# A change to a kernel

A Trainium2 kernel in Tile for eight cores. Each change is traced through the code before it is run; then its result is given, and at the end why.

## The inputs

From the reference program:

~~~python
D_MODEL = 1024
BATCH = 1
SEQ = 1024
DEPTH = 1
CHUNK = 64
Q_BLOCK = 128
SGU_CHUNK = 128
HEAD_DIM = 64
D_ATTN = D_MODEL // 2
N_ATTN_HEADS = D_ATTN // HEAD_DIM
D_SGU = D_MODEL // 2
SGU_GROUP_DIM = 64
N_SGU_GROUPS = D_SGU // SGU_GROUP_DIM
D_MIX = D_ATTN + D_SGU
D_IN = 3 * D_ATTN + N_ATTN_HEADS + 2 * D_SGU
D_FF = -(-8 * D_MODEL // (3 * 256)) * 256
EPS = 1e-6
D_MIX_2 = D_MODEL
SC_WIDTH = D_MIX_2 // 4
SC_GROUPS = 4
SC_KERNEL = 3
GDN_WIDTH = D_MIX_2 // 2
GDN_HEADS = 4
GDN_HEAD_DIM = GDN_WIDTH // GDN_HEADS
GDN_CONV = 4
GDN_CHUNK = 64
SB_WIDTH = D_MIX_2 - SC_WIDTH - GDN_WIDTH
SB_HEADS = 4
SB_HEAD_DIM = SB_WIDTH // SB_HEADS
SB_BLOCK = 128
D_FF_2 = 256 * ((8 * D_MODEL // 3 + 255) // 256)
FFN_CONV = 3
NORM_EPS = 1e-6
SPLIT_SIZES = (SC_WIDTH, SC_WIDTH, SC_WIDTH,
               GDN_WIDTH, GDN_WIDTH, GDN_WIDTH, GDN_WIDTH, GDN_HEADS, GDN_HEADS,
               SB_WIDTH, SB_WIDTH, SB_WIDTH)
_drawn_inputs = setup_float32
def setup_float32(seed=0):
    out = dict(first_inputs(seed))
    for name, value in second_inputs(seed + 1).items():
        if name != "x":
            out[name + "_2"] = value
    return out
def setup_float32(seed=0):
    import zlib
    import numpy as np
    out = dict(_drawn_inputs(seed))
    spreads = {}
    factors = {'sgu_ln_g': 3.972,
     'sgu_ln_b': 8.0,
     'w_gdn_norm_2': 8.0,
     'w_norm_ffn_2': 4.312,
     'w_norm_final_2': 2.784}
    for name, (base, spread) in spreads.items():
        noise = np.random.default_rng([zlib.crc32(name.encode()), seed]).standard_normal(out[name].shape)
        drawn = base * np.exp(spread * noise) if base else spread * noise
        out[name] = __import__('jax').numpy.asarray(drawn.astype(out[name].dtype))
    for name, factor in factors.items():
        out[name] = (out[name] * factor).astype(out[name].dtype)
    return out
def setup_inputs():
    return {k: jnp.asarray(v).astype(jnp.bfloat16) for k, v in setup_float32(0).items()}
~~~

## The kernel

This version passes the check below. Parts that the changes do not touch are left out, as marked.

~~~python
import numpy as np
import ml_dtypes
from concourse.libnrt import PhysicalAddress, get_dma_mask_from_physical, logical_to_physical_core_id
from concourse import mybir
import concourse.bass as bass
AF = mybir.ActivationFunctionType
ALU = mybir.AluOpType
AX = mybir.AxisListType
BF = mybir.dt.bfloat16
F32 = mybir.dt.float32
G = [list(range(8))]
NEG = -1.0e30
EPS = 1e-6
FF = 352
FT = [(0, 128), (128, 128), (256, 96)]
DBG = None
def input_shard_spec():
    c8 = ("core_a", "core_b", "hbm")
    return {"w_down": (None, c8, None), "w_ffn_down_2": (None, c8, None)}
def _consts():
    i = np.arange(128)
    r, c = i[:, None], i[None, :]
# ... lines 23 to 35 left out
    def um(m):
        return ((p64 // (2 * m) == f64 // (2 * m)) & (f64 % (2 * m) >= m) & (p64 % (2 * m) < m)).astype(np.float32)
# ... lines 38 to 51 left out
        for par in range(2):
# ... lines 53 to 59 left out
    return cb, cf, sm.astype(ml_dtypes.bfloat16), fl
def bc(ap, shape):
    return ap.to_broadcast(shape)
def kernel(tc, ins, outs):
    nc = tc.nc
    V, S, T, GP, SY = nc.vector, nc.scalar, nc.tensor, nc.gpsimd, nc.sync
    out = outs[0]
    dbg_list = DBG
    def dbg(name, ap):
        if dbg_list is None:
            return
        d = nc.dram_tensor("dbg_" + name, list(ap.shape), ap.dtype)
        SY.dma_start(out=d[:], in_=ap)
        dbg_list.append("dbg_" + name)
# ... lines 74 to 96 left out
    with es:
# ... lines 98 to 102 left out
        def pt(shape, dt=F32, tag="A"):
            return ps.tile(shape, dt, name="ps" + tag, tag=tag, bufs=5 if tag == "A" else 3)
        pool = es.enter_context(ExitStack())
        b1 = pool.enter_context(tc.sbuf_pool(name="b1", bufs=1, reuse_waits="tile"))
        cb = cp.tile([128, cb_np.shape[1]], BF, name="cb")
# ... lines 108 to 116 left out
        UM = cb[:, 1024:1408].rearrange("p (l f) -> p l f", l=6)
        R1 = b1.tile([32, 128], BF, name="R1")
        RT1 = cp.tile([128, 32], F32, name="RT1")
        S.dma_start(out=R1[0:8, :], in_=ins["mix_norm_g"][0].rearrange("(k p) -> k p", p=128))
        SY.dma_start(out=R1[8:16, :], in_=ins["out_norm_g"][0].rearrange("(k p) -> k p", p=128))
        S.dma_start(out=R1[16:24, :], in_=ins["ffn_norm_g"][0].rearrange("(k p) -> k p", p=128))
        SY.dma_start(out=R1[24:32, :], in_=ins["b_s"][0])
        g_mix, g_out, g_ffn, bsT = RT1[:, 0:8], RT1[:, 8:16], RT1[:, 16:24], RT1[:, 24:32]
        xT = ap_.tile([128, 8, 1024], BF, name="xT", tag="A16a")
        wall = b1.tile([128, 8, 193], BF, name="wall")
# ... lines 127 to 132 left out
        sel = b1.tile([16, 8, 128], BF, name="sel")
        SY.dma_start(out=sel[:], in_=sel_d[:, :, :])
        cf = cp.tile([128, cf_np.shape[1]], F32, name="cf")
        SY.dma_start(out=cf[:], in_=cf_d[:, :])
        epsb = cp.tile([128, 1], F32, name="epsb")
        V.memset(epsb[:], EPS)
        def bcast(name, ap, n, pl=cp, eng=GP):
            t = pl.tile([128, n], BF, name=name)
            eng.dma_start(out=t[:], in_=ap.partition_broadcast(128))
            return t
# ... lines 143 to 152 left out
        wz = wp.tile([128, 8, 1024], BF, name="wz", tag="W16a")
        SY.dma_start(out=wz[:, :, 512:1024], in_=w_in[:, :, 2056:2568])
        SY.dma_start(out=wz[:, :, 0:512], in_=w_in[:, :, 1544:2056])
        wsT = b1.tile([128, 8, 128], BF, name="wsT")
# ... lines 157 to 160 left out
        xown = b1.tile([128, 1024], BF, name="xown")
        SY.dma_start(out=xown[:], in_=x[bass.ds(pid * 128, 128), :])
        wo = wp.tile([128, 8, 1024], BF, name="wo", tag="W16b")
        SY.dma_start(out=wo[:], in_=w_out)
        wgu = wp.tile([128, 8, 2 * FF], BF, name="wgu", tag="W11")
        SY.dma_start(out=wgu[:, :, 0:FF], in_=w_gu[:, :, bass.ds(pid * FF, FF)])
        SY.dma_start(out=wgu[:, :, FF:2 * FF], in_=w_gu[:, :, bass.ds(pid * FF + 2816, FF)])
        wd = wp.tile([128, 3, 1024], BF, name="wd", tag="W6")
        for i, (o, n) in enumerate(FT):
            SY.dma_start(out=wd[0:n, i, :], in_=w_dn[o:o + n, :])
        RT = cp.tile([128, 64], F32, name="RT")
# ... lines 172 to 177 left out
        smk = cp.tile([128, 4, 128], BF, name="smk")
        SY.dma_start(out=smk[:], in_=sm_d[bass.ds(pid, 1)].squeeze(0))
        flg = cp.tile([128, 8], F32, name="flg")
        SY.dma_start(out=flg[:], in_=fl_d[bass.ds(pid, 1)].squeeze(0))
        hs = pid // 2
        wm = wp.tile([128, 8, 1152], BF, name="wm", tag="W16a")
        wgz = wm[:, :, 640:1152]
        def ldm(dst, off, n, after=None):
            if after is not None:
                GP.tensor_copy(wm[0:1, 0, dst:dst + 1], after)
            SY.dma_start(out=wm[:, :, dst:dst + n], in_=w_mi[:, :, bass.ds(off, n)])
        V.memset(wm[:, :, 512:544], 0.0)
        wab = cp.tile([128, 8, 8], BF, name="wab")
        wo2 = wp.tile([128, 8, 1024], BF, name="wo2", tag="W16b")
        wgu2 = wp.tile([128, 8, 2 * FF], BF, name="wgu2", tag="W11")
        wd2 = wp.tile([128, 3, 1024], BF, name="wd2", tag="W6")
        def rstd_small(ss, n, D, name):
            v = rot.tile([128, n], F32, name="rsv" + name)
            V.tensor_scalar(out=v[:], in0=ss, scalar1=1.0 / D, scalar2=EPS, op0=ALU.mult, op1=ALU.add)
            r = rot.tile([128, n], F32, name="rsr" + name)
            GP.tensor_tensor(out=r[:], in0=v[:], in1=nhalf[:, 0:n], op=ALU.pow)
            return r
        junk = cp.tile([128, 1024], BF, name="junk")
        epsq = cp.tile([128, 11], F32, name="epsq")
# ... lines 202 to 204 left out
        class RowNorm:
            def __init__(self, name, n):
                self.name, self.n = name, n
                self.parts = rot.tile([128, n], F32, name="sqp" + name)
                self.mean = rot.tile([128, 1], F32, name="sqm" + name)
            def add(self, src, i):
                w = src.shape[-1]
                S.activation(out=junk[:, 0:w], in_=src, func=AF.Square, scale=1.0 / 32, accum_out=self.parts[:, i:i + 1])
            def pow(self, src):
                r = rot.tile([128, 1], F32, name="rsr" + self.name)
                GP.tensor_tensor(out=r[:], in0=src, in1=nhalf[:, 0:1], op=ALU.pow)
                return r
            def rstd(self):
                V.tensor_tensor_reduce(out=self.parts[:], in0=self.parts[:], in1={2: epsq[:, 0:2], 3: epsq[:, 8:11], 5: epsq[:, 2:7]}[self.n], scale=1.0, scalar=0.0, op0=ALU.add, op1=ALU.add, accum_out=self.mean[:])
                return self.pow(self.mean[:])
        def warm(n):
            p = pt([128, 512], tag="B")
            for _ in range(n):
                T.matmul(p[:], lhsT=ident, rhs=cb[:, 0:512], start=True, stop=True)
        def norm_ag(xf, r, gcol, name, w0, w1, inside=False):
            xn = rot.tile([128, 1024], BF, name="xn", bufs=1)
            def scaled(i):
                c = slice(i * 256, (i + 1) * 256)
                V.tensor_scalar(out=xn[:, c], in0=xf[:, c], scalar1=r, scalar2=None, op0=ALU.mult)
# ... lines 229 to 235 left out
            for i in range(4):
                own.append(rot.tile([128, 2, 128], BF, name="xnp%d" % i))
                got.append(ap_.tile([128, 8, 2, 128], BF, name="xg%s%d" % (name, i), tag="xg%d" % i))
# ... lines 239 to 255 left out
        def gmm(p, w, c0, n, got, h, ks):
            for k in ks:
                T.matmul(p[0:n, :], lhsT=w[:, k, c0:c0 + n], rhs=got[k // 2][:, 4 * h:4 * h + 4, k % 2, :], start=(k == 0), stop=(k == 7))
        def a2a(dst, src):
            with tc.collective(replica_groups=G, shared_outs=[dst], sems=1) as cc:
                (s,) = cc.sems
                n = cc.remote_dma_broadcast_einops(dst, src, remote_sem=s, rearrange="R p S f -> S p R f")
                cc.wait_inc(s, n, acquire=[dst])
        PEE, ACTE = mybir.EngineType.PE, mybir.EngineType.Activation
        DVEE = mybir.EngineType.DVE
# ... lines 266 to 276 left out
        def warm0(n):
            for _ in range(n):
                T.matmul(pw_[:], lhsT=ident, rhs=cb[:, 0:256], start=True, stop=True)
# ... lines 280 to 282 left out
        for k in range(8):
            sq = b1.tile([128, 1024], BF, name="sq", bufs=4)
# ... lines 285 to 294 left out
            def squares(sq, k):
                for t in range(8):
                    T.matmul(pcl[:, t:t + 1], lhsT=sq[:, t * 128:(t + 1) * 128], rhs=onesb[:, 0:1], start=(k == 1 and t == 0), stop=(k == 7 and t == 7))
                for h in range(2):
                    T.matmul(pss[h][:], lhsT=onesb, rhs=sq[:, h * 512:(h + 1) * 512], start=(k == 1), stop=(k == 7))
# ... lines 300 to 306 left out
        xo = b1.tile([128, 8, 128], BF, name="xo")
        GP.tensor_tensor(out=xo[:], in0=xT[:, :, bass.ds(pidg * 128, 128)], in1=bc(g_mix.unsqueeze(2), [128, 8, 128]), op=ALU.mult)
        R = b1.tile([64, 128], BF, name="R")
        V.memset(R[:], 0.0)
        def row(i, n, ap):
            SY.dma_start(out=R[i:i + n, 0:ap.shape[-1]], in_=ap)
# ... lines 313 to 325 left out
        def zproj(h):
            pz[h] = pt([128, 512], tag="B" if h else "A")
            for k in range(8):
                if k in ((2, 4) if h else (4,)):
                    yield
                T.matmul(pz[h][:], lhsT=xo[:, k, :], rhs=wz[:, k, h * 512:(h + 1) * 512], start=(k == 0), stop=(k == 7))
        rt = b1.tile([128, 8], F32, name="rt")
        S.activation(out=rt[:], in_=pcl[:], func=AF.Ln, scale=1.0 / 1024, bias=epsb[:])
        S.activation(out=rt[:], in_=rt[:], func=AF.Exp, scale=-0.5)
        rbc = b1.tile([128, 1024], F32, name="rbc")
        def rows(h, step):
            sl_ = slice(h * 512, (h + 1) * 512)
            if step == 0:
                S.activation(out=rbc[:, sl_], in_=pss[h][:], func=AF.Ln, scale=1.0 / 1024, bias=epsb[:])
            else:
                S.activation(out=rbc[:, sl_], in_=rbc[:, sl_], func=AF.Exp, scale=-0.5)
        qT = b1.tile([65, 1024], BF, name="qT", tag="t2b")
        kT = b1.tile([65, 1024], BF, name="kT", tag="t2c")
        GP.memset(kT[64:65, :], -1.0)
        flog = b1.tile([128, 8], F32, name="flog")
        for hh in range(2):
            V.tensor_tensor(out=flog[:, hh * 4:hh * 4 + 4].unsqueeze(2), in0=pvf[hh][:, :, 64:65], in1=rt[:, hh * 4:hh * 4 + 4].unsqueeze(2), op=ALU.mult)
        V.tensor_scalar(out=flog[:], in0=flog[:], scalar1=bfv[:], scalar2=None, op0=ALU.add)
        fa = b1.tile([128, 8], F32, name="fa")
        V.scalar_tensor_tensor(out=fa[:], in0=flog[:], scalar=-1.0, in1=flog[:], op0=ALU.mult, op1=ALU.min)
        rows(0, 0)
        S.activation(out=fa[:], in_=fa[:], func=AF.Exp)
        S.activation(out=fa[:], in_=fa[:], func=AF.Ln, bias=1.0)
        rows(0, 1)
        lf = b1.tile([128, 8], F32, name="lf")
        V.scalar_tensor_tensor(out=lf[:], in0=flog[:], scalar=0.0, in1=fa[:], op0=ALU.min, op1=ALU.subtract)
        lfi = b1.tile([128, 8], F32, name="lfi")
        V.tensor_tensor_scan(out=lfi[:], data0=onesf[:, 0:8], data1=lf[:], initial=0.0, op0=ALU.mult, op1=ALU.add)
        V.tensor_tensor(out=lfi[:], in0=lfi[:], in1=lf[:], op=ALU.subtract)
# ... lines 360 to 365 left out
        V.scalar_tensor_tensor(out=qT[0:64, sl0], in0=pqk[0][0:64, :], scalar=0.125, in1=rbc[0:64, sl0], op0=ALU.mult, op1=ALU.mult)
        cneg = b1.tile([128, 8], F32, name="cneg")
        V.tensor_scalar(out=cneg[:], in0=pc[:], scalar1=-1.0, scalar2=None, op0=ALU.mult)
        chl = b1.tile([128, 2, 8], BF, name="chl")
        V.tensor_copy(chl[:, 0, :], cneg[:])
        V.tensor_tensor(out=chl[:, 1, :], in0=cneg[:], in1=chl[:, 0, :], op=ALU.subtract)
        V.tensor_tensor(out=kT[0:64, sl0], in0=pqk[0][64:128, :], in1=rbc[64:128, sl0], op=ALU.mult)
        rows(1, 0)
        rows(1, 1)
        cbc = b1.tile([128, 1024], F32, name="cbc", tag="f4")
        rto = b1.tile([128, 1], F32, name="rto")
# ... lines 377 to 379 left out
        cT = b1.tile([16, 128], BF, name="cT")
        S.activation(out=cT[:], in_=pct[:], func=AF.Copy)
        next(z1)
        z0 = zproj(0)
        vaug = b1.tile([128, 8, 65], BF, name="vaug")
# ... lines 385 to 387 left out
        def cbcast(h):
            pb = pt([128, 512])
            for t in range(4):
                T.matmul(pb[:, t * 128:(t + 1) * 128], lhsT=sel[:, 4 * h + t, :], rhs=cT[:], start=True, stop=True)
            S.activation(out=cbc[:, h * 512:(h + 1) * 512], in_=pb[:], func=AF.Copy)
        def drain(g):
            for _ in g:
                pass
        mb = b1.tile([128, 8], BF, name="mb")
        mx = b1.tile([128, 16], F32, name="mx")
# ... lines 398 to 412 left out
        def mrow(ts):
            p = pt([1, len(ts), 128], tag="B")
            for i, t in enumerate(ts):
                T.matmul(p[:, i, :], lhsT=mb[:, t:t + 1], rhs=ident, start=True, stop=True)
            S.activation(out=qT[64:65, ts[0] * 128:(ts[-1] + 1) * 128], in_=p[:].rearrange("a t n -> a (t n)"), func=AF.Copy)
        PTt = [ap_.tile([128, 2, 1024], BF, name="PT%d" % i, tag="xg%d" % i) for i in range(4)]
        asend = b1.tile([128, 8, 64], BF, name="asend")
        def probs(h, j):
            q0 = max(j, 4 * h)
            nq = (4 * h + 4 - q0) * 128
            c0 = q0 * 128
            pq = pt([128, 512])
            T.matmul(pq[:, 0:nq], lhsT=kT[:, j * 128:(j + 1) * 128], rhs=qT[:, c0:c0 + nq], start=True, stop=q0 != j)
            if q0 == j:
                T.matmul(pq[:, 0:128], lhsT=ident, rhs=cmaskT, start=False, stop=True)
            S.activation(out=PTt[j // 2][:, j % 2, c0:c0 + nq], in_=pq[:, 0:nq], func=AF.Exp, bias=cneg[:, j:j + 1])
        po = {}
        def attend(t):
            if t % 4 == 0:
                po[t // 4] = pt([128, 4, 65])
            for j in range(t + 1):
                T.matmul(po[t // 4][:, t % 4, :], lhsT=PTt[j // 2][:, j % 2, t * 128:(t + 1) * 128], rhs=vaug[:, j, :], start=(j == 0), stop=(j == t))
        def attended(h):
            rc = rot.tile([128, 4, 1], F32, name="rc")
            V.reciprocal(rc[:], po[h][:, :, 64:65])
            V.tensor_tensor(out=asend[:, 4 * h:4 * h + 4, :], in0=po[h][:, :, 0:64], in1=bc(rc[:], [128, 4, 64]), op=ALU.mult)
        zu = b1.tile([128, 512], BF, name="zu")
        zv = b1.tile([128, 512], F32, name="zv")
        def gelu():
            S.activation(out=zv[:], in_=pz[1][:], func=AF.Gelu, scale=rto[:])
            S.activation(out=zu[:], in_=pz[0][:], func=AF.Gelu, scale=rto[:])
        sg = b1.tile([128, 512], F32, name="sg")
        mgs = b1.tile([128, 512], BF, name="mgs")
        mTs = b1.tile([128, 4, 128], BF, name="mTs")
        def sgu():
            st6 = b1.tile([128, 6], F32, name="st6")
            V.bn_stats(out=st6[:], in_=zv[:])
            mv = b1.tile([128, 2], F32, name="mv")
# ... lines 451 to 453 left out
            zn = b1.tile([128, 512], BF, name="zn")
# ... lines 455 to 463 left out
            ss = b1.tile([128, 1], F32, name="ssg")
# ... lines 465 to 474 left out
        x1 = cp.tile([128, 1024], F32, name="x1", tag="xa")
        def sgu_out():
            hp = []
            for h in range(2):
                hp.append(pt([128, 512], tag="B"))
                for k in range(4):
                    T.matmul(hp[h][:], lhsT=mTs[:, k, :], rhs=wo[:, 4 + k, h * 512:(h + 1) * 512], start=(k == 0), stop=(k == 3))
                yield
            for h in range(2):
                V.tensor_tensor(out=x1[:, h * 512:(h + 1) * 512], in0=hp[h][:], in1=xown[:, h * 512:(h + 1) * 512], op=ALU.add)
# ... lines 485 to 490 left out
        V.scalar_tensor_tensor(out=qT[0:64, sl1], in0=pqk[1][0:64, :], scalar=0.125, in1=rbc[0:64, sl1], op0=ALU.mult, op1=ALU.mult)
        V.tensor_tensor(out=kT[0:64, sl1], in0=pqk[1][64:128, :], in1=rbc[64:128, sl1], op=ALU.mult)
# ... lines 493 to 529 left out
        arecv = b1.tile([128, 8, 64], BF, name="arecv")
# ... lines 531 to 540 left out
        ssa = b1.tile([128, 1], F32, name="ssa")
        S.activation(out=junk[:, 512:1024], in_=af, func=AF.Square, accum_out=ssa[:])
# ... lines 543 to 546 left out
        mTa = b1.tile([128, 4, 128], BF, name="mTa")
        next(so)
        nf1 = RowNorm("f1", 3)
        V.tensor_tensor(out=mTa[:], in0=pp[:], in1=bc(g_out[:, 0:4].unsqueeze(2), [128, 4, 128]), op=ALU.mult)
# ... lines 551 to 562 left out
        CW = (256, 256, 256, 128, 128)
        CO = (0, 256, 512, 768, 896)
        def down_reduce(bF, hT, wd, res, name, tag, piece, at, first=()):
            x2 = cp.tile([128, 1024], F32, name=name, tag=tag)
            ys = [bF.tile([128, 8, w], BF, name="ys%d" % c) for c, w in enumerate(CW)]
            yr = [ap_.tile([128, 8, 256], BF, name="yr%d" % c, tag="yr%d" % c) for c in range(4)]
            ins_ = [yr[0], yr[1], yr[2], yr[3][:, 0:4, :], yr[3][:, 4:8, :]]
            ins_ = [y[:] if c < 3 else y.rearrange("p a (b f) -> p (a b) f", b=2) for c, y in enumerate(ins_)]
            def mm(c, t0):
                w = CW[c]
                nt = 512 // w
                p = pt([128, nt, w])
                for t in range(nt):
                    for i, (o, n) in enumerate(FT):
                        T.matmul(p[:, t, :], lhsT=hT[0:n, i, (t0 + t) * 128:(t0 + t + 1) * 128], rhs=wd[0:n, i, CO[c]:CO[c] + w], start=(i == 0), stop=(i == 2))
                S.activation(out=ys[c][:, t0:t0 + nt, :], in_=p[:], func=AF.Copy)
# ... lines 579 to 586 left out
                def wait(c):
                    cc.wait_inc(cc.sems[c], ns[c], acquire=[ins_[c]])
# ... lines 589 to 645 left out
        hT = bF.tile([128, 3, 1024], BF, name="hT")
        def evac1(h, i, pg, pu):
            n = FT[i][1]
            sgt = rot.tile([128, 512], BF, name="sgt")
            S.activation(out=sgt[0:n, :], in_=pg[0:n, :], func=AF.Silu)
            V.tensor_tensor(out=hT[0:n, i, h * 512:(h + 1) * 512], in0=sgt[0:n, :], in1=pu[0:n, :], op=ALU.mult)
        gate_up(wgu, got, evac1)
        nf, nm = RowNorm("fn", 5), RowNorm("m2", 5)
        y2 = bF.tile([128, 1024], F32, name="y2")
        def piece1(x, c):
            sl = slice(CO[c], CO[c] + CW[c])
            V.tensor_tensor(out=y2[:, sl], in0=x[:, sl], in1=fg[:, sl], op=ALU.mult)
            def squares():
                nf.add(x[:, sl], c)
                nm.add(y2[:, sl], c)
            return squares
        x2, es_ = down_reduce(bF, hT, wd, x1, "x2", "xb", piece1, (3, 0))
        m2 = rot.tile([128, 2], F32, name="m2")
        my = rot.tile([128, 1], F32, name="my")
        V.tensor_tensor_reduce(out=nf.parts[:], in0=nf.parts[:], in1=epsq[:, 2:7], scale=1.0, scalar=0.0, op0=ALU.add, op1=ALU.add, accum_out=m2[:, 0:1])
        V.tensor_reduce(out=my[:], in_=nm.parts[:], axis=AX.X, op=ALU.add)
        V.scalar_tensor_tensor(out=m2[:, 1:2], in0=m2[:, 0:1], scalar=EPS, in1=my[:], op0=ALU.mult, op1=ALU.add)
        rr = rot.tile([128, 2], F32, name="rr")
        GP.tensor_tensor(out=rr[:], in0=m2[:], in1=nhalf[:, 0:2], op=ALU.pow)
        r, rb = rr[:, 0:1], rr[:, 1:2]
        own, got = norm_ag(y2, rr[:, 1:2], g_mix2, "m2", 8, 0, True)
# ... lines 672 to 678 left out
        x3 = cp.tile([128, 1024], F32, name="x3", tag="xa")
        S.activation(out=x3[:], in_=y2[:], func=AF.Copy, scale=r)
        dbg("x3", x3[:])
        pool.close()
# ... lines 683 to 685 left out
        PEE, ACTE = mybir.EngineType.PE, mybir.EngineType.Activation
        es2 = ExitStack()
        es2.enter_context(tc.manual_schedule(engines={ACTE, PEE}))
        def drain(g):
            for _ in g:
                pass
        def gen(f, *a):
            f(*a)
            yield
# ... lines 695 to 697 left out
        gz = b2.tile([128, 512], BF, name="gz")
# ... lines 699 to 702 left out
        def acc_step(kp):
            for p, c0, h in zip(accs, (128, 128, 256, 256), (0, 1, 0, 1)):
                gmm(p, wm, c0, 128, got, h, (2 * kp, 2 * kp + 1))
        ab = b2.tile([128, 8], F32, name="ab")
        nab = b2.tile([128, 8], F32, name="nab")
        nea = b2.tile([128, 4], F32, name="nea")
        S.preload_act_table_set("natural_log_exp_and_others")
        S.activation(out=nea[:], in_=alog[:], func=AF.Exp)
        V.tensor_tensor(out=ab[:, 0:4], in0=pab[:, 0:4], in1=dtb[:], op=ALU.add)
        V.tensor_scalar(out=ab[:, 4:8], in0=pab[:, 4:8], scalar1=-1.0, scalar2=None, op0=ALU.mult)
        V.scalar_tensor_tensor(out=nab[:], in0=ab[:], scalar=-1.0, in1=ab[:], op0=ALU.mult, op1=ALU.min)
        S.activation(out=nab[:], in_=nab[:], func=AF.Exp)
        S.activation(out=nab[:], in_=nab[:], func=AF.Ln, bias=1.0)
        V.scalar_tensor_tensor(out=ab[:], in0=ab[:], scalar=0.0, in1=nab[:], op0=ALU.max, op1=ALU.add)
        gg = b2.tile([128, 4], F32, name="gg")
        V.scalar_tensor_tensor(out=gg[:], in0=ab[:, 0:4], scalar=-1.0, in1=nea[:], op0=ALU.mult, op1=ALU.mult)
# ... lines 719 to 722 left out
        gcs = b2.tile([128, 4, 4], F32, name="gcs")
        V.tensor_copy(gcs[:], pgc[:])
        gc, gl = gcs[:, 0, :], gcs[:, 1, :]
        rv = b2.tile([128, 4, 2], F32, name="rv")
        V.tensor_copy(rv[:, :, 0], gc)
        V.tensor_tensor(out=rv[:, :, 1], in0=gc, in1=ab[:, 4:8], op=ALU.subtract)
        dx = b2.tile([128, 4, 2, 64], F32, name="dx", tag="f2")
        V.tensor_tensor(out=dx[:], in0=bc(id64f.unsqueeze(1).unsqueeze(1), [128, 4, 2, 64]), in1=bc(rv[:].unsqueeze(3), [128, 4, 2, 64]), op=ALU.mult)
        acc_step(1)
        pE = pt([128, 4, 2, 64], tag="B")
        T.matmul(pE[:], lhsT=ident, rhs=bc(maskAU.unsqueeze(1), [128, 4, 2, 64]), start=True, stop=False)
        T.matmul(pE[:], lhsT=bdf, rhs=dx[:], start=False, stop=True)
        gsnd = b2.tile([128, 8, 134], F32, name="gsnd", tag="gx")
        grcv = b2.tile([128, 8, 134], F32, name="grcv")
        gs4 = gsnd[:].rearrange("p (h two) f -> p h two f", two=2)
        pre = b2.tile([128, 4, 6], F32, name="pre")
        V.tensor_copy(pre[:, :, 0], rv[:, :, 1])
        V.tensor_tensor(out=pre[:, :, 1], in0=gl, in1=gc, op=ALU.subtract)
        V.tensor_scalar(out=pre[:, :, 2], in0=ab[:, 4:8], scalar1=-1.0, scalar2=None, op0=ALU.mult)
        V.tensor_copy(pre[:, :, 3], gc)
        V.tensor_copy(pre[:, :, 4:6], gcs[:, 2:4, :].rearrange("p i h -> p h i"))
        Ex = b2.tile([128, 4, 2, 64], F32, name="Ex", tag="EL")
        V.tensor_tensor(out=Ex[:], in0=pE[:], in1=bc(gc.unsqueeze(2).unsqueeze(3), [128, 4, 2, 64]), op=ALU.subtract)
        for d in range(2):
            S.activation(out=gs4[:, :, d, 128:134], in_=pre[:], func=AF.Exp)
            S.activation(out=gs4[:, :, d, 0:128], in_=Ex[:].rearrange("p h k f -> p h (k f)"), func=AF.Exp)
        a2a(grcv[:], gsnd[:])
        S.activation(out=gz[:], in_=pz[:], func=AF.Silu)
        GP.tensor_tensor(out=gz[:].rearrange("p (h d) -> p h d", h=4), in0=gz[:].rearrange("p (h d) -> p h d", h=4),
                         in1=bc(wgn[:].unsqueeze(1), [128, 4, 128]), op=ALU.mult)
        EA, EU = grcv[:, :, 0:64], grcv[:, :, 64:128]
        def sE(i):
            return grcv[:, :, 128 + i]
        def egl(h, t):
            return grcv[:, t, 132 + h:133 + h]
        dgw = b2.tile([128, 12, 128], BF, name="dgw")
        for i in range(12):
            V.tensor_scalar(out=dgw[:, i, :], in0=ident, scalar1=RT[:, 16 + i:17 + i], scalar2=None, op0=ALU.mult)
        dgs = b2.tile([64, 3, 32], BF, name="dgs")
        for i in range(3):
            V.tensor_scalar(out=dgs[32:64, i, :], in0=cb[32:64, 32:64], scalar1=RT[32:64, 28 + i:29 + i], scalar2=None, op0=ALU.mult)
        cq = b2.tile([128, 1027], BF, name="cq", tag="g1")
        ck = b2.tile([128, 1027], BF, name="ck", tag="g2")
        cv = b2.tile([128, 1027], BF, name="cv")
        gvc = b2.tile([64, 1024], BF, name="gvc")
        sT = b2.tile([128, 1024], BF, name="sT")
        scb = b2.tile([128, 1024], BF, name="scb")
        pr = b2.tile([64, 1026], BF, name="pr")
# ... lines 771 to 773 left out
        uz = b2.tile([128, 2, 8, 64], BF, name="uz")
        GP.memset(uz[:], 0.0)
        def sl(h):
            return slice(h * 512, (h + 1) * 512)
        def slc(h):
            return slice(3 + h * 512, 3 + (h + 1) * 512)
        def evac(eng, dst, src):
            if eng is S:
                S.activation(out=dst, in_=src, func=AF.Copy)
            else:
                eng.tensor_copy(dst, src)
        def proj(c0, h, eng, dst):
            p = pt([128, 512], tag="B")
            for k in range(0, 8, 2):
                if k:
                    yield
                gmm(p, wm, c0, 128, got, h, (k, k + 1))
            evac(eng, dst, p[:])
            yield
        qk = b2.tile([128, 2, 1024], BF, name="qk", tag="qk")
        def conv(src, dst, w0, n, h, tag):
            p = pt([128, 512], tag=tag)
            for i in range(4):
                if i == 2:
                    yield
                T.matmul(p[0:n, :], lhsT=dgw[0:n, w0 + i, 0:n], rhs=src[0:n, h * 512 + i:h * 512 + i + 512], start=(i == 0), stop=(i == 3))
            S.activation(out=dst, in_=p[0:n, :], func=AF.Silu)
            yield
        Um = [ap_.tile([128, 6, 4, 64], BF, name="Um%d" % h, tag="yr%d" % h) for h in range(2)]
        kbd = ap_.tile([128, 2, 8, 128], BF, name="kbd", tag="yr2")
        kbg, kdec = kbd[:, 0], kbd[:, 1]
        AMt = ap_.tile([128, 4, 4, 128], BF, name="AMt", tag="yr3")
        AM = [[AMt[:, 2 * hf + h] for h in range(2)] for hf in range(2)]
        vb = b2.tile([128, 8, 64], BF, name="vb")
        svt = b2.tile([128, 8, 64], BF, name="svt")
        AT = b2.tile([128, 8, 64], BF, name="AT")
        ks = b2.tile([128, 4, 8], F32, name="ks")
        qs2 = b2.tile([128, 3, 8], F32, name="qs2")
        Xs, Zs = [None, None], [None, None]
        idb = bc(id64b.unsqueeze(1), [128, 4, 64])
        def blk(hf):
            return [(t, h, slice(64 * h, 64 * h + 64)) for t in range(4) for h in range(2)]
        def half(hf):
            return slice(4 * hf, 4 * hf + 4)
        pls, pkks = [None, None], [None, None]
        def norms(hf):
            sq = r2.tile([128, 512], BF, name="sq2")
            V.tensor_tensor(out=sq[:], in0=qk[:, 1, sl(hf)], in1=qk[:, 1, sl(hf)], op=ALU.mult)
            pkks[hf] = pt([128, 4, 64], tag="A")
            for t, h, hp in blk(hf):
                c0 = (4 * hf + t) * 128 + h * 64
                T.matmul(pkks[hf][hp, t, :], lhsT=qk[:, 1, c0:c0 + 64], rhs=qk[:, 1, c0:c0 + 64], start=True, stop=True)
            pls[hf] = pt([128, 4], tag="A")
            for t in range(4):
                T.matmul(pls[hf][:, t:t + 1], lhsT=sq[:, t * 128:(t + 1) * 128], rhs=onesb[:, 0:1], start=True, stop=True)
        def lower(hf):
            ts_ = half(hf)
            U1 = r2.tile([128, 4, 64], F32, name="U1")
            V.tensor_tensor(out=U1[:], in0=EU[:, ts_, :], in1=pkks[hf][:], op=ALU.mult)
            V.tensor_scalar(out=ks[:, 0, ts_], in0=pls[hf][:], scalar1=EPS, scalar2=None, op0=ALU.add)
            V.reciprocal(ks[:, 1, ts_], ks[:, 0, ts_])
            Ub = r2.tile([128, 4, 64], BF, name="Ub")
            V.tensor_tensor(out=Ub[:], in0=U1[:], in1=bc(ks[:, 1, ts_].unsqueeze(2), [128, 4, 64]), op=ALU.mult)
            for l0, l1, eng in ((0, 1, V), (1, 2, V), (2, 6, GP)):
                n = l1 - l0
                eng.tensor_tensor(out=Um[hf][:, l0:l1], in0=bc(Ub[:].unsqueeze(1), [128, n, 4, 64]), in1=bc(UM[:, l0:l1, :].unsqueeze(2), [128, n, 4, 64]), op=ALU.mult)
        def start(hf):
            pX = pt([128, 4, 64], tag="A")
            for t, h, hp in blk(hf):
                T.matmul(pX[hp, t, :], lhsT=Um[hf][hp, 0, t, :], rhs=id64b[hp, :], start=True, stop=True)
            X = r2.tile([128, 4, 64], BF, name="X%d" % hf)
            V.tensor_tensor(out=X[:], in0=idb, in1=pX[:], op=ALU.subtract)
            Z = r2.tile([128, 4, 64], BF, name="Z%d" % hf)
            V.tensor_tensor(out=Z[:], in0=idb, in1=Um[hf][:, 0], op=ALU.subtract)
            Xs[hf], Zs[hf] = X, Z
        def level(hf, l):
            X, Z = Xs[hf], Zs[hf]
# ... lines 851 to 854 left out
            Y = r2.tile([128, 4, 64], BF, name="Y%d" % hf)
            S.activation(out=Y[:], in_=pY[:], func=AF.Copy, scale=-1.0)
            if l < 5:
                pX = pt([128, 4, 64], tag="A")
                for t, h, hp in blk(hf):
                    T.matmul(pX[hp, t, :], lhsT=Z[hp, t, :], rhs=Y[hp, t, :], start=True, stop=True)
                Xn = r2.tile([128, 4, 64], BF, name="X%d" % hf)
# ... lines 862 to 867 left out
            Zn = r2.tile([128, 4, 64], BF, name="Z%d" % hf)
# ... lines 869 to 871 left out
        def ktok(hf):
            ts_ = half(hf)
            V.tensor_tensor(out=ks[:, 2, ts_], in0=ks[:, 1, ts_], in1=sE(1)[:, ts_], op=ALU.mult)
            pk = pt([128, 4, 128], BF, tag="B")
            for t in range(4):
                T.transpose(pk[:, t, :], qk[:, 1, (4 * hf + t) * 128:(4 * hf + t + 1) * 128], ident)
            V.tensor_tensor(out=kbg[:, ts_, :], in0=pk[:], in1=bc(sE(0)[:, ts_].unsqueeze(2), [128, 4, 128]), op=ALU.mult)
            V.tensor_tensor(out=kdec[:, ts_, :], in0=pk[:], in1=bc(ks[:, 2, ts_].unsqueeze(2), [128, 4, 128]), op=ALU.mult)
            yield
        def vtok():
            GP.tensor_tensor(out=ks[:, 3, :], in0=ks[:, 0, :], in1=phalf[:, 0:8], op=ALU.pow)
            V.tensor_tensor(out=ks[:, 3, :], in0=ks[:, 3, :], in1=sE(2), op=ALU.mult)
            pg = pt([128, 8, 64], BF, tag="B")
            for t in range(8):
                T.transpose(pg[:, t, :], gvc[:, t * 128:(t + 1) * 128], ident[0:64, 0:64])
            V.tensor_tensor(out=vb[:], in0=pg[:], in1=bc(ks[:, 3, :].unsqueeze(2), [128, 8, 64]), op=ALU.mult)
            yield
        def svtrans():
            pgv = pt([128, 8, 64], BF, tag="B")
            for t in range(8):
                T.transpose(pgv[:, t, :], cv[64:128, 3 + t * 128:3 + (t + 1) * 128], ident[64:128, 64:128])
            V.tensor_copy(svt[:], pgv[:])
            yield
        wn = [b2.tile([128, 4, 128], BF, name="wn%d" % h) for h in range(2)]
        wT = [b2.tile([128, 2, 4, 64], BF, name="wT%d" % h) for h in range(2)]
        def post(hf):
            Z = Zs[hf]
            pw = pt([128, 4, 128], tag="A")
            for t, h, hp in blk(hf):
                T.matmul(pw[hp, t, :], lhsT=Z[hp, t, :], rhs=kbg[hp, 4 * hf + t, :], start=True, stop=True)
            S.activation(out=wn[hf][:], in_=pw[:], func=AF.Copy, scale=-1.0)
            pu = pt([128, 4, 64], tag="A")
            for t, h, hp in blk(hf):
# ... lines 905 to 916 left out
        Sf = b2.tile([128, 64], F32, name="Sf")
        Sall = b2.tile([128, 16, 64], BF, name="Sall")
        V.memset(Sf[:], 0.0)
        V.memset(Sall[:, 0, :], 0.0)
        def scan():
            for n in range(15):
                t, h = n // 2, n % 2
                p = pt([128, 64], tag="A")
                T.matmul(p[:], lhsT=kdec[:, t, :], rhs=uz[:, h, t, :], start=True, stop=False)
                T.matmul(p[:], lhsT=AM[t // 4][h][:, t % 4, :], rhs=Sall[:, n, :], start=False, stop=True)
                V.scalar_tensor_tensor(out=Sall[:, n + 1, :], in0=Sf[:], scalar=egl(h, t), in1=p[:], op0=ALU.mult, op1=ALU.add)
                if n < 14:
                    V.scalar_tensor_tensor(out=Sf[:], in0=Sf[:], scalar=egl(h, t), in1=p[:], op0=ALU.mult, op1=ALU.add)
                yield n
        send2 = b2.tile([128, 8, 160], BF, name="send2")
        def wtrans(hf):
            Z = Zs[hf]
            for h in range(2):
                hp = slice(64 * h, 64 * h + 64)
                pw = pt([128, 4, 64], tag="B")
                for t in range(4):
                    T.matmul(pw[:, t, :], lhsT=kbg[hp, 4 * hf + t, :], rhs=Z[hp, t, :], start=True, stop=True)
                S.activation(out=wT[hf][:, h], in_=pw[:], func=AF.Copy, scale=-1.0)
                yield
        def outp(hf):
            ts_ = half(hf)
            pv = pt([128, 4, 64], tag="B")
            for t, h, hp in blk(hf):
                T.matmul(pv[hp, t, :], lhsT=wT[hf][:, h, t, :], rhs=Sall[:, 2 * (4 * hf + t) + h, :], start=True, stop=True)
            vn = r2.tile([128, 4, 64], BF, name="vn")
            for h in range(2):
                hp = slice(64 * h, 64 * h + 64)
                V.tensor_tensor(out=vn[hp], in0=pv[hp], in1=uz[hp, h, ts_, :], op=ALU.add)
            pint = pt([128, 4, 64], tag="B")
            for t, h, hp in blk(hf):
                n = 2 * (4 * hf + t) + h
                T.matmul(pint[hp, t, :], lhsT=qk[:, 0, n * 64:(n + 1) * 64], rhs=Sall[:, n, :], start=True, stop=True)
            og = r2.tile([128, 4, 64], F32, name="og")
            V.tensor_tensor(out=og[:], in0=pint[:], in1=bc(sE(3)[:, ts_].unsqueeze(2), [128, 4, 64]), op=ALU.mult)
            yield
            pia = pt([128, 4, 64], tag="B")
            for t, h, hp in blk(hf):
                T.matmul(pia[hp, t, :], lhsT=AT[hp, 4 * hf + t, :], rhs=vn[hp, t, :], start=True, stop=True)
            V.tensor_tensor(out=og[:], in0=og[:], in1=pia[:], op=ALU.add)
            V.tensor_tensor(out=send2[:, ts_, 0:64], in0=og[:], in1=bc(qs2[:, 1, ts_].unsqueeze(2), [128, 4, 64]), op=ALU.mult)
            yield
        def inner():
            sq = b2.tile([128, 1024], BF, name="sqq", tag="EL")
            V.tensor_tensor(out=sq[:], in0=qk[:, 0, :], in1=qk[:, 0, :], op=ALU.mult)
            pkq = pt([128, 8, 64], tag="B")
            for t in range(8):
                for h in range(2):
                    c0 = t * 128 + h * 64
                    T.matmul(pkq[64 * h:64 * h + 64, t, :], lhsT=qk[:, 1, c0:c0 + 64], rhs=qk[:, 0, c0:c0 + 64], start=True, stop=True)
            pl = pt([128, 8], tag="B")
            for t in range(8):
                T.matmul(pl[:, t:t + 1], lhsT=sq[:, t * 128:(t + 1) * 128], rhs=onesb[:, 0:1], start=True, stop=True)
            V.tensor_scalar(out=qs2[:, 0, :], in0=pl[:], scalar1=EPS, scalar2=128.0, op0=ALU.add, op1=ALU.mult)
            GP.tensor_tensor(out=qs2[:, 1, :], in0=qs2[:, 0, :], in1=nhalf[:, 0:8], op=ALU.pow)
            A1 = b2.tile([128, 8, 64], F32, name="A1", tag="EU")
            V.tensor_tensor(out=A1[:], in0=EA, in1=pkq[:], op=ALU.mult)
            GP.tensor_tensor(out=AT[:], in0=A1[:], in1=bc(ks[:, 1, :].unsqueeze(2), [128, 8, 64]), op=ALU.mult)
            yield
        qs = b2.tile([128, 4, 128], BF, name="qs")
        tmpq = b2.tile([128, 4, 128], BF, name="tmpq")
        SA = ap_.tile([128, 16, 512], BF, name="SA", tag="A16a")
        SPt, At = SA[:, 0:8, :], SA[:, 8:16, :]
        qsf = qs[64:128].rearrange("p a b -> p (a b)")
        def sb_q():
            sq4 = sT[0:64, :].rearrange("p (i two c) -> p i two c", i=4, two=2)
            for par in range(2):
                V.tensor_scalar(out=tmpq[64:128, par::2, :], in0=sq4[:, par::2, 1, :], scalar1=flg[0:64, 4 + par:5 + par], scalar2=None, op0=ALU.mult)
                V.tensor_scalar(out=qs[64:128, par::2, :], in0=sq4[:, par::2, 0, :], scalar1=flg[0:64, 6 + par:7 + par], scalar2=None, op0=ALU.mult)
            V.tensor_tensor(out=qs[64:128], in0=qs[64:128], in1=tmpq[64:128], op=ALU.add)
        def zmm(j, stop):
            p = pt([128, 512], tag="B")
            s0 = (j // 2) * 128
            T.matmul(p[:, s0:512], lhsT=sT[64:128, j * 128:(j + 1) * 128], rhs=qsf[:, s0:512], start=True, stop=stop)
            return p, s0
        def msk(tl, j, eng):
            i = j // 2
            m = smk[:, 2 * (i % 2) + (j % 2), :]
            eng.tensor_tensor(out=tl[:, j, i * 128:(i + 1) * 128], in0=tl[:, j, i * 128:(i + 1) * 128], in1=m, op=ALU.mult)
        def sb1():
            ps_ = []
            for j in range(8):
                ps_.append((j,) + zmm(j, True))
                if j % 2:
                    yield
                    for jj, p, s0 in ps_:
                        S.activation(out=SPt[:, jj, s0:512], in_=p[:, s0:512], func=AF.Softplus)
                        msk(SPt, jj, GP)
                    ps_ = []
            yield
        def sb2(j):
# ... lines 1012 to 1019 left out
                if n >= 768 and j2 < 7:
                    n = 0
                    yield
            S.activation(out=At[:, j, s0:512], in_=p[:, s0:512], func=AF.Exp)
            msk(At, j, V)
            yield
        def sbpv(i):
            p = pt([128, 64], tag="B")
            for j in range(2 * i + 2):
                T.matmul(p[:], lhsT=At[:, j, i * 128:(i + 1) * 128], rhs=svt[:, j, :], start=(j == 0), stop=(j == 2 * i + 1))
            par = i % 2
            V.tensor_scalar(out=send2[:, 2 * i, 64:128], in0=p[:], scalar1=flg[:, 2 + par:3 + par], scalar2=None, op0=ALU.mult)
            V.tensor_scalar(out=send2[:, 2 * i + 1, 64:128], in0=p[:], scalar1=flg[:, par:par + 1], scalar2=None, op0=ALU.mult)
            yield
        def sgate(h):
            V.tensor_tensor(out=pr[32:64, 2 + h * 512:514 + h * 512], in0=scb[64:96, sl(h)], in1=scb[96:128, sl(h)], op=ALU.mult)
            yield
        def sconv():
            yc = b2.tile([64, 1024], BF, name="yc")
            ps_ = []
            for h in range(2):
                p = pt([128, 512])
                ps_.append(p)
                for i in range(3):
                    T.matmul(p[32:64, :], lhsT=dgs[32:64, i, :], rhs=pr[32:64, h * 512 + i:h * 512 + i + 512], start=(i == 0), stop=(i == 2))
            yield
            for h in range(2):
                V.tensor_tensor(out=yc[32:64, sl(h)], in0=ps_[h][32:64, :], in1=scb[32:64, sl(h)], op=ALU.mult)
            pyc = pt([128, 8, 32], BF, tag="B")
            for t in range(8):
                T.transpose(pyc[:, t, :], yc[32:64, t * 128:(t + 1) * 128], ident[32:64, 32:64])
            V.tensor_copy(send2[:, :, 128:160], pyc[:])
            yield
        acc_step(2)
        acc_step(3)
        for h in range(2):
            evac((S, V)[h], ck[:, slc(h)], accs[h][:])
        for h in range(2):
            evac((S, V)[h], cv[:, slc(h)], accs[2 + h][:])
        drain(proj(0, 0, V, cq[:, slc(0)]))
        drain(conv(ck, qk[:, 1, sl(0)], 4, 128, 0, "A"))
        drain(conv(ck, qk[:, 1, sl(1)], 4, 128, 1, "A"))
        drain(conv(cv, gvc[:, sl(0)], 8, 64, 0, "B"))
        norms(0)
        norms(1)
        lower(0)
        lower(1)
        drain(proj(0, 1, S, cq[:, slc(1)]))
        start(0)
        drain(conv(cv, gvc[:, sl(1)], 8, 64, 1, "B"))
        start(1)
        def fill1():
            yield from conv(cq, qk[:, 0, sl(0)], 0, 128, 0, "B")
            yield from proj(384, 0, S, sT[:, sl(0)])
            yield from proj(384, 1, S, sT[:, sl(1)])
            yield from ktok(0)
            yield from conv(cq, qk[:, 0, sl(1)], 0, 128, 1, "B")
            yield from ktok(1)
            sb_q()
            yield from vtok()
            yield from svtrans()
            yield from sb1()
            S.preload_act_table_set("natural_log_exp_and_others")
        def fill2():
            yield from inner()
            yield from proj(512, 0, S, scb[:, sl(0)])
            yield from proj(512, 1, S, scb[:, sl(1)])
            yield from wtrans(0)
            yield from sgate(0)
            yield from wtrans(1)
            yield from sgate(1)
            for j in range(7, -1, -1):
                yield from sb2(j)
        f1, f2 = fill1(), fill2()
        def fill(n):
            for _ in range(n):
                if next(f1, 0) == 0:
                    next(f2, None)
        for l in range(1, 6):
            a, b = level(0, l), level(1, l)
            next(a)
            next(b)
            fill(1)
            next(a)
            next(b)
            next(a)
            next(b)
            fill(3)
        po = [post(0), post(1)]
        next(po[0])
        next(po[1])
        fill(1)
        next(po[0])
        next(po[1])
        fill(2)
        for _ in scan():
            fill(2)
        drain(f1)
        es2.close()
        es2.enter_context(tc.manual_schedule(engines={ACTE}))
        sc = sconv()
        next(sc)
        drain(outp(1))
        drain(outp(0))
        drain(sc)
        drain(f2)
        for i in range(4):
            drain(sbpv(i))
        es2.close()
        dbg("qc", qk[:, 0, :])
        dbg("kc", qk[:, 1, :])
        dbg("send2", send2[:])
        recv2 = b2.tile([128, 8, 160], BF, name="recv2")
        a2a(recv2[:], send2[:])
        es_ = ExitStack()
        es_.enter_context(tc.manual_schedule(engines={PEE, ACTE, mybir.EngineType.DVE}))
        mg = rot.tile([128, 1024], BF, name="xn", bufs=1)
        mT = rot.tile([128, 8, 128], BF, name="xnT", bufs=1)
        nf2 = RowNorm("f2", 2)
        x4 = cp.tile([128, 1024], F32, name="x4", tag="xb")
        og4 = recv2[:, :, 0:64]
        sbv = recv2[:, :, 64:128].rearrange("p (h two) d -> p h two d", two=2)
        def mtr(i, eng):
            pp = pt([128, 2, 128], BF)
            for k in range(2):
                T.transpose(pp[:, k, :], mg[:, (2 * i + k) * 128:(2 * i + k + 1) * 128], ident)
            evac(eng, mT[:, 2 * i:2 * i + 2, :], pp[:])
        warm(8)
        V.tensor_copy(mg[:, 0:256].rearrange("p (r d) -> p r d", r=8), recv2[:, :, 128:160])
        V.tensor_tensor(out=mg[:, 768:1024].rearrange("p (h d) -> p h d", h=4), in0=sbv[:, :, 0, :], in1=sbv[:, :, 1, :], op=ALU.add)
        mtr(0, S)
        mtr(3, S)
        so = b2.tile([128, 4], F32, name="so")
        ro = b2.tile([128, 4], F32, name="ro")
        for h in range(4):
            V.tensor_tensor_reduce(out=junk[:, h * 128:(h + 1) * 128], in0=recv2[:, 2 * h:2 * h + 2, 0:64], in1=recv2[:, 2 * h:2 * h + 2, 0:64],
                                   scale=1.0, scalar=0.0, op0=ALU.mult, op1=ALU.add, accum_out=so[:, h:h + 1])
        S.activation(out=ro[:], in_=so[:], func=AF.Ln, scale=1.0 / 128, bias=epsb[:])
        S.activation(out=ro[:], in_=ro[:], func=AF.Exp, scale=-0.5)
        t1 = b2.tile([128, 512], F32, name="t1", tag="EU")
        V.tensor_tensor(out=t1[:].rearrange("p (h two d) -> p h two d", h=4, two=2), in0=og4.rearrange("p (h two) d -> p h two d", two=2),
                        in1=gz[:].rearrange("p (h two d) -> p h two d", h=4, two=2), op=ALU.mult)
        pso = [pt([128, 512]) for _ in range(2)]
        def part(ks):
            for h, p in enumerate(pso):
                for k in ks:
                    T.matmul(p[:], lhsT=mT[:, k, :], rhs=wo2[:, k, h * 512:(h + 1) * 512], start=(k == 0), stop=False)
        part((0, 1, 6, 7))
        for i in range(2):
            V.tensor_tensor(out=mg[:, 256 + i * 256:512 + i * 256].rearrange("p (h d) -> p h d", h=2), in0=t1[:, i * 256:(i + 1) * 256].rearrange("p (h d) -> p h d", h=2),
                            in1=bc(ro[:, 2 * i:2 * i + 2].unsqueeze(2), [128, 2, 128]), op=ALU.mult)
            mtr(1 + i, S)
        part((2, 3))
# ... lines 1173 to 1184 left out
        hT2 = bF.tile([128, 3, 1024], BF, name="hT2")
        ub = [[bF.tile([128, 1026], BF, name="ub%d%d" % (i, gu)) for gu in range(2)] for i in range(3)]
        for i in range(3):
            for gu in range(2):
                GP.memset(ub[i][gu][:, 0:2], 0.0)
        dgf = bF.tile([128, 2, 3, 128], BF, name="dgf")
        def fw(gu, i, tap):
            n = FT[i][1]
            return RT[0:n, 32 + gu * 9 + i * 3 + tap:33 + gu * 9 + i * 3 + tap]
        for gu in range(2):
            for tap in range(3):
                n = FT[2][1]
                V.tensor_scalar(out=dgf[0:n, gu, tap, 0:n], in0=ident[0:n, 0:n], scalar1=fw(gu, 2, tap), scalar2=None, op0=ALU.mult)
        def evac2(h, i, pg, pu):
            n = FT[i][1]
# ... lines 1200 to 1202 left out
            for gu, p in enumerate((pg, pu)):
# ... lines 1204 to 1206 left out
                else:
                    S.activation(out=b[0:n, 2 + o:2 + o + 512], in_=p[0:n, :], func=AF.Copy)
                t0 = rF.tile([128, 512], F32, name="uc%d" % gu)
                if pe:
# ... lines 1211 to 1213 left out
                else:
                    pc = t0
                    S.activation(out=t0[0:n, :], in_=p[0:n, :], func=AF.Copy, scale=fw(gu, i, 2))
                    for tap in range(2):
                        V.scalar_tensor_tensor(out=t0[0:n, :], in0=b[0:n, o + tap:o + tap + 512], scalar=fw(gu, i, tap), in1=t0[0:n, :], op0=ALU.mult, op1=ALU.add)
# ... lines 1219 to 1221 left out
        fin = [ap_.tile([128, 7, 256], BF, name="fin%d" % c, tag="xg%d" % c) for c in range(4)]
        gate_up(wgu2, got, evac2)
        nl = RowNorm("fn2", 5)
        def piece2(x, c):
            sl = slice(CO[c], CO[c] + CW[c])
            return lambda: nl.add(x[:, sl], c)
        for f in fin:
            GP.memset(f[:], 0.0)
        x5, es_ = down_reduce(bF, hT2, wd2, x4, "x5", "xa", piece2, (4, 4), (0, 1))
        es_.close()
        r = nl.rstd()
        xf = [cp.tile([128, 256], BF, name="xf%d" % c) for c in range(4)]
# ... lines 1234 to 1253 left out
~~~

## The check

Each version is built for the chip and then run in the instruction-level simulator with its race detector on. The run must end, and the outputs must be finite and agree with the reference within bounds. A version can fail by a data race, a semaphore race, a deadlock, NaN or inf, wrong values, a read of memory that it has not written, or a refusal by the build. The simulator fills memory that was never written with NaN and refuses most reads of bytes that still belong to an earlier tile. Tile gives a tile its slot at its first write; tiles of one tag take their slots in the order in which the code first writes them, while other ready work may be reordered; a deadlock over slots is found when the kernel is built.

## Change 1, to the kernel above

~~~diff
--- before.py
+++ after.py
@@ -958,7 +958,7 @@
             for t, h, hp in blk(hf):
                 T.matmul(pia[hp, t, :], lhsT=AT[hp, 4 * hf + t, :], rhs=vn[hp, t, :], start=True, stop=True)
             V.tensor_tensor(out=og[:], in0=og[:], in1=pia[:], op=ALU.add)
-            V.tensor_tensor(out=send2[:, ts_, 0:64], in0=og[:], in1=bc(qs2[:, 1, ts_].unsqueeze(2), [128, 4, 64]), op=ALU.mult)
+            GP.tensor_tensor(out=send2[:, ts_, 0:64], in0=og[:], in1=bc(qs2[:, 1, ts_].unsqueeze(2), [128, 4, 64]), op=ALU.mult)
             yield
         def inner():
             sq = b2.tile([128, 1024], BF, name="sqq", tag="EL")
@@ -1029,7 +1029,7 @@
                 T.matmul(p[:], lhsT=At[:, j, i * 128:(i + 1) * 128], rhs=svt[:, j, :], start=(j == 0), stop=(j == 2 * i + 1))
             par = i % 2
             V.tensor_scalar(out=send2[:, 2 * i, 64:128], in0=p[:], scalar1=flg[:, 2 + par:3 + par], scalar2=None, op0=ALU.mult)
-            V.tensor_scalar(out=send2[:, 2 * i + 1, 64:128], in0=p[:], scalar1=flg[:, par:par + 1], scalar2=None, op0=ALU.mult)
+            S.activation(out=send2[:, 2 * i + 1, 64:128], in_=p[:], func=AF.Copy, scale=flg[:, par:par + 1])
             yield
         def sgate(h):
             V.tensor_tensor(out=pr[32:64, 2 + h * 512:514 + h * 512], in0=scb[64:96, sl(h)], in1=scb[96:128, sl(h)], op=ALU.mult)
@@ -1044,11 +1044,11 @@
                     T.matmul(p[32:64, :], lhsT=dgs[32:64, i, :], rhs=pr[32:64, h * 512 + i:h * 512 + i + 512], start=(i == 0), stop=(i == 2))
             yield
             for h in range(2):
-                V.tensor_tensor(out=yc[32:64, sl(h)], in0=ps_[h][32:64, :], in1=scb[32:64, sl(h)], op=ALU.mult)
+                (V, GP)[h].tensor_tensor(out=yc[32:64, sl(h)], in0=ps_[h][32:64, :], in1=scb[32:64, sl(h)], op=ALU.mult)
             pyc = pt([128, 8, 32], BF, tag="B")
             for t in range(8):
                 T.transpose(pyc[:, t, :], yc[32:64, t * 128:(t + 1) * 128], ident[32:64, 32:64])
-            V.tensor_copy(send2[:, :, 128:160], pyc[:])
+            S.activation(out=send2[:, :, 128:160], in_=pyc[:], func=AF.Copy)
             yield
         acc_step(2)
         acc_step(3)
@@ -1117,9 +1117,11 @@
         drain(f1)
         es2.close()
         es2.enter_context(tc.manual_schedule(engines={ACTE}))
+        o1 = outp(1)
+        next(o1)
         sc = sconv()
         next(sc)
-        drain(outp(1))
+        drain(o1)
         drain(outp(0))
         drain(sc)
         drain(f2)
~~~

### Trace

1. The hunks in order.
 - `outp`: the last multiply into `send2[:, ts_, 0:64]` moves from `V` to `GP`; operands `og`, `qs2`, `send2`.
 - `sbpv`: the write of `send2[:, 2 * i + 1, 64:128]` moves from `V` to an `S.activation` Copy with a per-partition scale, reading PSUM `p`.
 - `sconv`: the `yc` multiply becomes `(V, GP)[h]`, reading `ps_[h][32:64, :]` and `scb[32:64, sl(h)]`.
 - `sconv`: the copy of `pyc` to `send2[:, :, 128:160]` moves to `S`.
 - Tail: `o1 = outp(1)` is started before `sconv`; `drain(o1)` follows.

2. Hunk 1 operands. `og = r2.tile([128, 4, 64], F32, name="og")` takes its pool from `r2`, and `qs2 = b2.tile([128, 3, 8], F32, name="qs2")` and `send2 = b2.tile([128, 8, 160], BF, name="send2")` come from `b2`. The `b2` tiles already serve GpSimd: `GP.tensor_tensor(out=qs2[:, 1, :], ...)` and `GP.tensor_tensor(out=AT[:], ...)`. For `og`, is `r2` an SBUF pool? Its creation is in omitted lines; however `lower` has `GP` read `Ub`, an `r2` tile, so it is SBUF. The PSUM input `pia` is consumed one line earlier, by `V.tensor_tensor(out=og[:], in0=og[:], in1=pia[:], op=ALU.add)`. The moved multiply therefore touches SBUF only. The broadcast on a free dimension matches the one in the `AT` multiply.

3. Hunk 2. `p = pt([128, 64], tag="B")` is PSUM, and ScalarE may read PSUM. `flg[:, par:par + 1]` is a [128,1] F32 SBUF operand, a legal pointer scale according to the Trainium skill's page ScalarE: Activation LUTs. The Copy with a pointer scale also stands in `S.activation(out=t0[0:n, :], in_=p[0:n, :], func=AF.Copy, scale=fw(gu, i, 2))`. For i=0, `flg` column 0 is used; for i=1, column 1; for i=3, column 1 again. These match the old `par`. V and S both read `p` in one bank; Tile serializes a same-bank pair of two engines, so no collision follows.

4. Hunk 3, unrolled. `for h in range(2): p = pt([128, 512]); ps_.append(p)`. Which memory is `ps_[1]`? `pt` returns `ps.tile(shape, dt, name="ps" + tag, tag=tag, ...)`, and each of these tiles is the output of `T.matmul(p[32:64, :], lhsT=dgs[32:64, i, :], ...)`. TensorE writes only PSUM, so `ps_[0]` and `ps_[1]` are both PSUM.
 - h=0: `V.tensor_tensor` with `in0=ps_[0][32:64, :]`, one PSUM input, legal.
 - h=1: `GP.tensor_tensor` with `in0=ps_[1][32:64, :]`, a GpSimd instruction with a PSUM operand.

5. Can anything turn the h=1 instruction aside? `(V, GP)[h]` is a plain Python tuple, with `V, S, T, GP, SY = nc.vector, nc.scalar, nc.tensor, nc.gpsimd, nc.sync`, so h=1 names GpSimd outright; it is not an engine-agnostic operation. The parallel `(S, V)[h]` for `evac` chooses between two engines that reach PSUM, unlike this pair. The generator does reach the line: `next(sc)` stops at the first `yield`, and `drain(sc)` runs the multiplies unconditionally. The Trainium skill's page PSUM — Partial Sum Buffer says that GpSimd has no PSUM port and that a GpSimd operation with a PSUM operand fails the back end's verifier. The instruction is therefore illegal on every schedule.

6. Hunk 4. `pyc` is a BF PSUM tile of [128, 8, 32]. The Trainium skill allows ScalarE to read any dtype from PSUM at element alignment; the output goes to SBUF `send2`. The shape [128, 8, 32] equals `send2[:, :, 128:160]`. This operand set is legal.

7. Hunk 5. `next(o1)` runs `outp(1)` through the `og` multiply by `sE(3)`, then stops at its first yield. It allocates `pv` and `pint` of tag B, with `bufs=3` for B. `next(sc)` then allocates two tiles of tag A. `drain(o1)` allocates `pia`.
 Does a suspended generator hold a B slot that blocks another? `pv` has its last read in the `vn` adds and `pint` in the `og` multiply, both issued before the yield. The two A tiles of `sconv` stay live until `drain(sc)`, across `outp(1)` and `outp(0)`; those functions use only B tiles.
 Is `Sall` complete? `for _ in scan(): fill(2)` has run in full, to `Sall[:, 15, :]`, which `outp(1)` reads at n=15. `uz`, `wT` and `AT` come from earlier calls; `fill2` yields `inner` and `wtrans` first. The order before the change also ran `outp(1)` ahead of `drain(f2)`, so the only crossing is with `sconv`'s first part, which shares no written tile with it.

8. Weighing. Hunks 1, 2, 4 and 5 close on the printed lines. The h=1 multiply in `sconv` puts a PSUM operand on GpSimd, with no condition and no schedule that avoids it. It is met when the instruction is built or verified, before any simulated access. The forecast is a refusal by the build.

Verdict before the run: the build refuses it (chance of passing: 2 in 100).

### Result

The version was refused by the build.

~~~text
ValueError: I-2330 (InstTensorTensor): ins[0], tensor 'psA_2280', is in PSUM, which the Pool engine (nc.gpsimd) cannot read or write, and the compiler refuses it. Issue this instruction on nc.vector or nc.scalar, or give it a tensor in SBUF
~~~

## Trying a fix

Steps 4 and 5 of the trace found this fault. The message's Pool engine is the `GP` that `(V, GP)[h]` picks at h=1, and its `ins[0]`, `psA_2280`, is `in0=ps_[1][32:64, :]`, a tile of tag "A" from `pt`. As long as it reads `ps_[1]` itself, the multiply has to run on an engine that reaches PSUM.

~~~diff
--- before.py
+++ after.py
@@ -1045,5 +1045,5 @@
             yield
             for h in range(2):
-                (V, GP)[h].tensor_tensor(out=yc[32:64, sl(h)], in0=ps_[h][32:64, :], in1=scb[32:64, sl(h)], op=ALU.mult)
+                V.tensor_tensor(out=yc[32:64, sl(h)], in0=ps_[h][32:64, :], in1=scb[32:64, sl(h)], op=ALU.mult)
             pyc = pt([128, 8, 32], BF, tag="B")
             for t in range(8):
~~~

Both `yc` multiplies run on VectorE again, with one PSUM input each, so the refusal goes. The other moved lines keep their engines: the GpSimd multiply reads `og` and `qs2`, and the two ScalarE copies read PSUM. The remaining risk is order: ScalarE has a manual schedule in the tail, so its new copies stand in code order, and their producers come earlier in the code. Tag B slots are taken in code order after their last readers. A pass is likely. Chance of passing: 88 in 100.

The patched version passed the check.

The run confirms that the build accepts the patched version and that the simulator run passes; it was not run on a chip. The patch cures the fault and gives up one part of the change, the h=1 `yc` multiply on GpSimd. An `S.activation` copy of `ps_[1][32:64, :]` to SBUF, read there by `GP`, could have kept it, untried. The other hunks passed together, so none is proven alone.

## Why change 1 failed

The rule that decides the case is the one that step 5 cites: GpSimd has no access to PSUM. Order and waits do not help, since the operand itself is refused.

Before the change `V.tensor_tensor` did both halves of `yc`, and VectorE may read one tensor input from PSUM. The GpSimd instructions printed near it, such as those for `qs2` and `AT`, read only SBUF tiles.

On a chip. The build refuses this version, so no program exists and nothing reaches a chip.

The trace in hindsight. The forecast of a refusal by the build was right. Steps 4 and 5 decided it, and they hold.

In step 7, "those functions use only B tiles" fits `outp`, whose `pv`, `pint` and `pia` are all of tag B. Its "which shares no written tile with it" fits the first part of `sconv`, which writes only its two A tiles.

The words "`uz`, `wT` and `AT` come from earlier calls" rest for `uz` likely on `post`, which is partly left out.

The patched version keeps hunks 1, 2, 4 and 5, and its pass shows that together they meet the check.

To carry over. When an elementwise instruction is moved to `nc.gpsimd`, or an engine is picked from a tuple by loop index, trace each operand, the output included, of each case that selects GpSimd to its allocation, and refuse any that lies in PSUM.
